# A change to a kernel

A Trainium2 kernel in Tile. Each change is traced through the code before it is run; then its result is given, and at the end why.

## The inputs

From the reference program:

~~~python
D_MODEL = 1024
BATCH = 1
SEQ = 256
DEPTH = 2
GRID_W = 64
CTX_LEN = 256
N_HEADS = 8
N_KV_HEADS = 2
HEAD_DIM = 128
Q_PER_KV = N_HEADS // N_KV_HEADS
ROPE_THETA = 10000.0
Q_BLOCK = 128
GLA_HEADS = 4
GLA_DK = D_MODEL // 2 // GLA_HEADS
GLA_DV = D_MODEL // GLA_HEADS
GLA_RANK = 16
GLA_TAU = 16.0
GLA_CHUNK = 64
CONV_CH = D_MODEL
CONV_WIDTH = 31
D_FF = -(-8 * D_MODEL // (3 * 256)) * 256
ALPHA = (2.0 * DEPTH) ** 0.25
BETA = (8.0 * DEPTH) ** -0.25
NORM_EPS = 1e-6
ATT_Q = N_HEADS * HEAD_DIM
ATT_KV = N_KV_HEADS * HEAD_DIM
GLA_K = GLA_HEADS * GLA_DK
GLA_V = GLA_HEADS * GLA_DV
N_BRANCH = 3
MEM_SPLITS = (ATT_KV, ATT_KV, GLA_K, GLA_V, 2 * GLA_RANK)
REST_SPLITS = (ATT_Q, GLA_K, GLA_V, 2 * CONV_CH, N_BRANCH * D_MODEL)
MEM_COLS = sum(MEM_SPLITS)
IN_COLS = MEM_COLS + sum(REST_SPLITS)
D_MIX = D_MODEL
N_MIXERS = 4
D_GROUP = D_MIX // N_MIXERS
MLA_HEADS = 4
MLA_Q_RANK = D_MODEL // 4
MLA_KV_RANK = D_MODEL // 8
MLA_NOPE = 64
MLA_ROPE = 32
CONV_WIDTH_2 = 3
def setup_inputs(seed=0):
    out = dict(first_inputs(seed))
    for name, value in second_inputs(seed + 1).items():
        if name != "x":
            out[name + "_2"] = value
    return out
def setup_inputs(seed=0):
    import zlib
    import numpy as np
    out = dict(_drawn_inputs(seed))
    spreads = {}
    factors = {'ctx': 4.276,
     'c_ctx': 3.286,
     'b_ada': 3.908,
     'q_norm': 38.585,
     'k_norm': 40.969,
     'gla_w_a2': 8.0,
     'gla_b_a': 5.518,
     'gla_norm': 58.639,
     'conv_b_dw': 8.0,
     'conv_ln_g': 35.425,
     'conv_ln_b': 30.262,
     'mla_q_norm_2': 3.652}
    for name, (base, spread) in spreads.items():
        noise = np.random.default_rng([zlib.crc32(name.encode()), seed]).standard_normal(out[name].shape)
        drawn = base * np.exp(spread * noise) if base else spread * noise
        out[name] = jnp.asarray(drawn.astype(out[name].dtype))
    for name, factor in factors.items():
        out[name] = (out[name] * factor).astype(out[name].dtype)
    return out
~~~

## The kernel

This version passes the check below. Parts that the changes do not touch are left out, as marked.

~~~python
import math
from contextlib import ExitStack, contextmanager, nullcontext
import numpy as np
import concourse.bass as bass
import concourse.tile as tile
from concourse import mybir
F32 = mybir.dt.float32
F32R = mybir.dt.float32r
U32 = mybir.dt.uint32
AF = mybir.ActivationFunctionType
ALU = mybir.AluOpType
AX = mybir.AxisListType
PSUM = bass.MemoryType.PSUM
D = 1024
DFF = 2816
ALPHA = 4.0 ** 0.25
EPS = 1e-6
IN_OFF = {"k": 0, "v": 256, "kg": 512, "vg": 1024, "glr": 2048, "q": 2080, "qg": 3104, "r": 3616, "a": 4640,
          "g": 5664, "gate": 6688}
WP = -100
CRATE0 = 1.3
CRATE1 = 1.0
# ... lines 23 to 26 left out
CP = 600
# ... lines 28 to 33 left out
NW = 8
RP = 0
HP2 = 0
HPN = 2
LF = 1, 1
LG = 1, 1
GLE = 0, 1
LRATE = 1.4
VG = 0, 1
# ... lines 43 to 51 left out
HW = 1
HRATE = 1.5
NRATE0 = 2.0
NRATE1 = 2.5
ET = mybir.EngineType
OENG = {ET.PE, ET.SP, ET.Activation, ET.DVE, ET.Pool}
FI = 2
SPL = 0
IA = 1
SH1 = -2,-1
HP = 1
PACT = 0
PADA = 0
PADB = 0
# ... lines 66 to 68 left out
KM = 1
# ... lines 70 to 72 left out
ISS = 1
MPRI = 0
DEFER = 1
WP2 = -400
WM = 0
MW = 3
MV = 3
MODR = 2.0
# ... lines 81 to 86 left out
HF = 4
HG = 6
HH = 4
MRATE = 1.0
SRATE = 1.5
PRATE = 1.5
# ... lines 93 to 100 left out
GY = 1
LR1 = 1.0
PO = 6
PW5 = 3
HT = 1
WQ = 2
WF = 0
WQI = 1
WFI = 0
EVP = 7
RB = 0
MP = 4
P2 = 0
EVM = 1
LPF = 0
LPS = 1
LP2 = 0
MIDC = 3
LEVELS = (128, 64, 32, 16, 8, 4, 2, 1)
def _consts():
# ... lines 121 to 129 left out
    t = np.arange(256)
    ang = np.concatenate([(t // 64).astype(f)[:, None] * inv, (t % 64).astype(f)[:, None] * inv], axis=-1).astype(f)
    cos, sin = np.cos(ang).astype(f), np.sin(ang).astype(f)
    cc = np.repeat(cos, 2, axis=1)
    ss = np.repeat(sin, 2, axis=1)
    ss[:, 0::2] *= f(-1)
    rope1 = np.stack([cc.reshape(2, 128, 128), ss.reshape(2, 128, 128)], 0).transpose(2, 0, 1, 3).reshape(128, 512)
# ... lines 137 to 158 left out
    m = [(j // (2 * s) == i // (2 * s)) for s in (8, 4, 2, 1)] + [j == i]
    masks = np.concatenate(m, axis=1).astype(np.uint32)
    return {"cst": c, "rope1": rope1, "blk2": b2, "swa": swa, "masks": masks}
class Act:
    def __init__(self, hi, lo, hp=None, lp=None, hl=None):
        self.hi, self.lo, self.hp, self.lp, self.hl = hi, lo, hp, lp, hl
    def cols(self, a, b):
        return Act([x[:, a:b] for x in self.hi], [x[:, a:b] for x in self.lo])
    def ks(self, a, b):
        return Act(self.hi[a:b], self.lo[a:b])
class Pair:
    def __init__(self, *parts):
        self.parts = parts
class Builder:
    NU = 71
    def __init__(self, ctx, tc, ins, out, dbg=None, stop=None):
# ... lines 175 to 187 left out
        P = lambda **k: ctx.enter_context(tc.tile_pool(**k))
# ... lines 189 to 197 left out
    def nm(self, p):
        self.n += 1
        return f"{p}{self.n}"
    def u(self, shape=(128, 512), dt=F32, p="u"):
        return self.up.tile(list(shape), dt, tag="u", name=self.nm(p))
    def w(self, shape, p, tag="w"):
        return self.wp.tile(list(shape), F32, tag=tag, name=self.nm(p), bufs=NW)
    def small(self, n=8, p="s"):
        return self.sp.tile([128, 8], F32, tag="s", name=self.nm(p))[:, 0:n]
    def mmp(self, shape=(128, 512), p="pm"):
        return self.pm.tile(list(shape), F32, tag="pm", name=self.nm(p))
    def psp(self, shape=(128, 512), p="ps"):
        return self.ps.tile(list(shape), F32, tag="ps", name=self.nm(p))
    @contextmanager
    def pri(self, d):
        tc = self.tc
        p = tc.cur_priority
        q = max(0, p + d)
        tc.cur_priority = q
        yield
        tc.cur_priority = p + (tc.cur_priority - q)
    def bg(self, lane, gens, rate=1.0):
        l = self.lanes.setdefault(lane, [[], rate, 0.0])
        l[0].extend(gens)
        l[1] = rate
    def step(self, l):
        while l[0]:
            try:
                next(l[0][0])
                return
            except StopIteration:
                l[0].pop(0)
    def tick(self):
        for l in self.lanes.values():
            if l[0]:
                l[2] += l[1]
                while l[2] >= 1.0:
                    l[2] -= 1.0
                    self.step(l)
    @staticmethod
    def pipe(n, *stages):
        for t in range(n + len(stages) - 1):
            for k in reversed(range(len(stages))):
                if 0 <= t - k < n:
                    stages[k](t - k)
            yield
    def run(self, gen):
        for _ in gen:
            pass
    def flush(self, *lanes):
        ls = [self.lanes[k] for k in lanes if k in self.lanes]
        while any(l[0] for l in ls):
            for l in ls:
                self.step(l)
    def tt(self, out, a, b, op, eng=None):
        return (eng or self.nc.vector).tensor_tensor(out=out, in0=a, in1=b, op=op)
    def stt(self, out, a, s, b, op0, op1):
        return self.nc.vector.scalar_tensor_tensor(out=out, in0=a, scalar=s, in1=b, op0=op0, op1=op1)
    def ts(self, out, a, s1, s2=None, op0=ALU.mult, op1=None, eng=None):
        kw = {} if op1 is None else {"op1": op1}
        return (eng or self.nc.vector).tensor_scalar(out=out, in0=a, scalar1=s1, scalar2=s2, op0=op0, **kw)
    def act(self, out, a, func=AF.Copy, **kw):
        self.last_act = self.nc.scalar.activation(out, a, func, **kw)
    def split(self, src, hi, lo, scale=None):
        if scale is None:
            self.nc.scalar.copy(hi, src)
            self.tt(lo, src, hi.bitcast(F32), ALU.subtract)
        else:
            self.act(hi, src, AF.Copy, scale=scale)
            self.stt(lo, src, scale, hi.bitcast(F32), ALU.mult, ALU.subtract)
    def rstd(self, ss, n, mul):
        t = self.small(n)
        self.ts(t, ss, mul, EPS, ALU.mult, ALU.add)
        r = self.small(n)
        self.tt(r, t, self.mhalf[:, 0:n], ALU.pow, self.nc.gpsimd)
        return r
    def uh(self, T, p):
        if T == 512:
            return self.u((128, 512), F32, p)
        t = self.spare.pop(p, None)
        if t is not None:
            return t[:, 1, :]
        t = self.spare[p] = self.u((128, 2, 256), F32, p)
        return t[:, 0, :]
# ... lines 282 to 295 left out
    def act_pairs(self, nk):
        hl = [self.u((128, 512), F32R, "hl") for _ in range(nk)]
        return Act([t[:, 0:256] for t in hl], [t[:, 256:512] for t in hl], hl=hl)
    def bcast_row(self, row):
        t = self.u((128, row.shape[-1]), F32, "bc")
        self.nc.sync.dma_start(t, row.partition_broadcast(128))
        return t
    def load_raw(self, w, r0, nk, c0, nc_):
        t = self.rp.tile([128, nk, nc_], F32, tag="raw", name=self.nm("raw"))
        src = w[r0 : r0 + 128 * nk, c0 : c0 + nc_].rearrange("(k p) c -> p k c", p=128)
        if self.behind:
            with self.tc.issue_after(self.behind.ins):
                self.nc.sync.dma_start(t, src)
        else:
            self.nc.sync.dma_start(t, src)
        return t
    def wsplit(self, src, shape, pri=None):
        hi = self.hp.tile(list(shape), F32R, tag="whi", name=self.nm("whi"))
        lo = self.lp.tile(list(shape), F32R, tag="wlo", name=self.nm("wlo"))
        self.nsplit += 1
        with self.pri(self.wpri if pri is None else pri):
            self.nc.scalar.copy(hi, src)
            on_pool = self.pool_lo and self.nsplit % self.pool_lo == 0
            after = self.lo_behind.pop() if self.lo_behind else None
            with self.tc.issue_after(after.ins) if after else nullcontext():
                self.tt(lo, src, hi.bitcast(F32), ALU.subtract, self.nc.gpsimd if on_pool else None)
        return hi, lo
    def fm(self, w, c0, ncols, nk=8):
        raw = None
        for m in range(ncols // 128):
            if m % 2 == 0:
                raw = self.load_raw(w, 0, nk, c0 + m * 128, min(256, ncols - m * 128))
            o = (m % 2) * 128
            yield self.wsplit(raw[:, :, o : o + 128], (128, nk, 128))
# ... lines 330 to 344 left out
    def proj_fm(self, w, c0, ncols, a, T, fm=None, done=(), wide=False):
        for p in done:
            yield p
            self.tick()
        for W in fm or self.fm(w, c0, ncols):
            p = self.mmp((128, 512 if wide else T))
            self.mm_fm(p[0 : W[0].shape[2]], W, a)
            yield p
            self.tick()
# ... lines 354 to 407 left out
    def mm_tm(self, p, a, t, kk, W, first, last):
        if isinstance(a, Pair):
            a, t = a.parts[t // 2], t % 2
        hi, lo = W
        sl = slice(t * 128, t * 128 + 128)
        f = self.nc.tensor.matmul
        f(p, lhsT=a.hi[kk][:, sl], rhs=hi, start=first, stop=False)
        f(p, lhsT=a.hi[kk][:, sl], rhs=lo, start=False, stop=False)
        return f(p, lhsT=a.lo[kk][:, sl], rhs=hi, start=False, stop=last)
# ... lines 417 to 467 left out
    def hooked(self, ins):
        if self.hook:
            f, self.hook = self.hook, None
            self.lo_after = ins
            f()
            self.lo_after = None
    def setup(self):
        nc, I = self.nc, self.I
        self.cst = self.cp.tile([128, 387], F32, name="cst")
# ... lines 477 to 479 left out
        sb = self.cp.tile([128, 256], F32R, name="selb")
        nc.vector.tensor_copy(sb, self.cst[:, 130:386])
        self.selb = [sb[:, 128 * s : 128 * s + 128] for s in range(2)]
        self.lorow = self.cst[:, 386:387]
        self.mhalf = self.cp.tile([128, 8], F32, name="mhalf")
        nc.vector.memset(self.mhalf, -0.5)
        self.onesk = self.cp.tile([128, 4], F32, name="onesk")
        nc.vector.memset(self.onesk[:, 0:1], 1.0)
        self.ones_d = self.cp.tile([128, 128], F32, name="ones_d")
        nc.vector.memset(self.ones_d, 1.0 / D)
        cr = self.u((128, 512), F32, "crow")
        nc.sync.dma_start(cr[0:8, 0:128], I["c_ctx"].rearrange("(k p) -> k p", p=128))
# ... lines 492 to 496 left out
        self.cT = self.cp.tile([128, 8, 32], F32, name="cT")
        nc.vector.memset(self.cT, 0.0)
        for s, hh in ((0, h), (1, h2)):
            self.ts(hh, pc[:, 8 * s : 8 * s + 8], 0.5)
            t = self.small(8)
            self.act(t, hh, AF.Tanh)
            self.stt(self.cT[:, :, s], t, 1.0, hh, ALU.add, ALU.mult)
        nc.vector.tensor_copy(self.cT[:, :, 2:4], self.cT[:, :, 0:2])
        self.x = {}
        self.modT = self.cp.tile([128, 2, 4, 8, 2], F32, name="modT")
        self.gate_rows = {}
    def tabs0(self):
        nc, I = self.nc, self.I
        rw = lambda n: I[n].rearrange("l (j p) -> (l j) p", p=128)
        self.vt0 = self.vectab("vt0", [rw("conv_b_dw"), rw("conv_ln_g"), rw("conv_ln_b"),
                                       I["gla_b_a"].rearrange("l d (j p) -> (l d j) p", p=128), rw("gla_norm")])
        self.vt0h = self.cp.tile([128, 68], F32, name="vt0h")
        self.ts(self.vt0h, self.vt0, 0.5)
        self.vt0n = self.cp.tile([128, 16], F32, name="vt0n")
        self.ts(self.vt0n, self.vt0[:, 48:64], -1.0)
        self.masks = self.cp.tile([128, 160], U32, name="masks")
        nc.sync.dma_start(self.masks, I["masks"])
        self.ptot = self.cp.tile([128, 2, 4], F32, name="ptot")
    def load_x(self):
        for s, nme in ((0, "ctx"), (1, "x")):
            for t in range(2):
                for hf in range(2):
                    tl = self.u((128, 512), F32, "x")
                    self.nc.sync.dma_start(tl, self.I[nme][0, t * 128 : t * 128 + 128, hf * 512 : hf * 512 + 512])
                    self.x[s, t, hf] = tl
    def vectab(self, name, specs):
        n = sum(a.shape[0] for a in specs)
        rows = self.u((128, 128), F32, "vr")
        o = 0
        for a in specs:
            self.nc.sync.dma_start(rows[o : o + a.shape[0], :], a)
            o += a.shape[0]
        p = self.psp((128, n))
        self.nc.tensor.transpose(p, rows[0:n, :], self.ident[0:n, 0:n])
        t = self.cp.tile([128, n], F32, name=name)
        self.nc.vector.tensor_copy(t, p)
        return t
    def ada_fns(self, l, parts, chunks=((0, 512), (512, 512)), psum=None):
# ... lines 540 to 543 left out
        def load(i):
            part, (c, n) = units[i]
            c0 = part * D + c
            b = self.u((128, 512), F32, "ab")
            nc.sync.dma_start(b[0:4, 0:n], I["b_ada"][l : l + 1, c0 : c0 + n].partition_broadcast(4))
            raws[i] = [], b
            m = 512 // n
            for k in range(0, 8, m):
                t = self.u((128, m, n), F32, "aw")
                nc.sync.dma_start(t, I["w_ada"][l, k * 128 : (k + m) * 128, c0 : c0 + n].rearrange("(k p) c -> p k c", p=128))
                raws[i][0].extend(t[:, j, :] for j in range(m))
# ... lines 555 to 573 left out
        def fin(i):
# ... lines 575 to 584 left out
            v = q.rearrange("p j (g c) -> p j c g", g=4)[:, :, 0:2, :]
            nc.vector.tensor_reduce(out=self.modT[:, l, slot, c // 128 : c // 128 + m, :], in_=v, axis=AX.X, op=ALU.add)
        return len(units), load, mm, fin
    def ada(self, l, parts, ahead=False):
        n, load, mm, fin = self.ada_fns(l, parts)
        for i in range(n + 1):
            if i < n:
                mm(i)
                if ahead and i + 1 < n:
                    load(i + 1)
                yield
            if i:
                fin(i - 1)
        yield
    def gates(self, l, part, streams):
        return {s: [self.gate_b(l, part, s, hf) for hf in range(2)] for s in streams}
    def gate_b(self, l, part, s, hf):
        p = self.psp()
        self.nc.tensor.matmul(p, lhsT=self.selb[s], rhs=self.gate_rows[l, part, hf], start=True, stop=True)
        g = self.u((128, 512), F32, "gb")
        self.act(g, p, AF.Copy, scale=1.0 / ALPHA)
        return g
    def bn(self, st, hf, x):
        self.nc.vector.bn_stats(st[:, hf, :], x)
    def stats_tile(self):
        return self.sp.tile([128, 2, 6], F32, tag="bn", name=self.nm("bn"), bufs=NW)
    def mean_rstd(self, st, eps=EPS):
        mv = self.small(2, "mv")
        self.nc.vector.bn_aggr(mv, st)
        return mv, self.rstd_of(mv[:, 1:2], None, eps)
    def rstd_of(self, v, mul, eps=EPS):
        e = self.small(1)
        if mul:
            self.ts(e, v, mul, eps, ALU.mult, ALU.add)
        else:
            self.ts(e, v, eps, None, ALU.add)
        r = self.small(1)
        self.tt(r, e, self.mhalf[:, 0:1], ALU.pow, self.nc.gpsimd)
        return r
# ... lines 624 to 637 left out
    def rms_tile(self, t, g):
        ss = self.small(2)
        for hf in range(2):
            j = self.u((128, 512), F32, "junk")
            self.act(j, self.x[1, t, hf], AF.Square, accum_out=ss[:, hf : hf + 1])
        s1 = self.small(1)
        self.tt(s1, ss[:, 0:1], ss[:, 1:2], ALU.add)
        r = self.rstd_of(s1, 1.0 / D)
        n = [self.u((128, 512), F32, "n") for _ in range(2)]
        ins = [self.stt(n[hf], self.x[1, t, hf], r, g[hf], ALU.mult, ALU.mult) for hf in range(2)]
        self.ns = [self.ns[-1], ins[1]]
        return n
    def to_T(self, nts, dst, c0, sc=None, sh=None, fast=True, k0=0, nk=8, ahead=0):
        nc = self.nc
        n = len(nts)
        W = 128 * n
# ... lines 654 to 656 left out
        def tr(i):
            p = self.psp((128, kk, W))
            for j in range(kk):
                k = k0 + kk * i + j
                for t in range(n):
                    nc.tensor.transpose(p[:, j, t * 128 : t * 128 + 128], nts[t][k // 4][:, (k % 4) * 128 : (k % 4) * 128 + 128], self.ident)
            st[i] = p
# ... lines 664 to 696 left out
        def lo(i):
            with self.tc.issue_after(behind.ins) if behind else nullcontext():
                low(i)
# ... lines 700 to 722 left out
    def mod_T(self, l, s, which, nts, a, c0, fast=True, k0=0, nk=8, ahead=0):
        m = self.modT
        return self.to_T(nts, a, c0, lambda k: m[:, l, 2 * which + 1, k, s : s + 1], lambda k: m[:, l, 2 * which, k, s : s + 1], fast, k0, nk, ahead)
    def post(self, l, part, w, r0, nk, a, streams, gname, bname, after, mid, gates=None, order=None, late=None, held=None):
# ... lines 727 to 766 left out
        def mid2():
            mid()
            with self.tc.issue_after(self.last_act.ins) if DEFER > 1 else nullcontext():
                for t2 in wait:
                    after(streams[tts[2] // 2], t2)
# ... lines 772 to 816 left out
    def headsT(self, tiles, h0):
        p = self.psp((128, 2, 256))
        for h in range(2):
            for t in range(2):
                self.nc.tensor.transpose(p[:, h, t * 128 : t * 128 + 128], tiles[t][:, h0 + h, :], self.ident)
        hl = [self.u((128, 2, 256), F32R, n) for n in ("hTh", "hTl")]
        self.split(p, *hl)
        return hl
    def attention(self, units, tm=False):
        nc = self.nc
        st = {}
        def norm(i):
            for j, (P, sm) in enumerate(st[i]):
                r = self.small(1)
                nc.vector.reciprocal(r, sm)
                if tm:
                    st[i][j] = P, r
                else:
                    self.act(P, P, AF.Copy, scale=r)
        def score(i):
            rows, _ = units[i]
            S = [self.psp((128, row[1] * 128)) for row in rows]
# ... lines 839 to 843 left out
            for s_, row, nm in zip(S, rows, nms):
                sink = row[3]
                if sink is None:
                    nc.vector.reduce_max(nm, s_, AX.X, negate=True)
                else:
                    nc.vector.reduce_max(nm, s_, AX.X)
                    self.ts(nm, nm, sink, -1.0, ALU.max, ALU.mult)
            for s_, row, nm in zip(S, rows, nms):
                P = self.w((128, row[1] * 128), "P")
# ... lines 853 to 860 left out
        def trans(i):
            if not tm:
                Ps, out = [P for P, _ in st[i]], []
                for j0 in range(0, Ps[0].shape[1] // 128, 2):
# ... lines 865 to 868 left out
                    hl = [self.wp.tile([128, 2, 2, 128], F32R, tag="w", name=self.nm("PT"), bufs=NW) for _ in range(2)]
# ... lines 870 to 881 left out
            for (_, r), pt in zip(st[i], pts):
                PT = self.w(pt.shape, "PT")
# ... lines 884 to 932 left out
                    def fin(po, h=h, sl=sl):
                        self.split(po, oact.hi[h][:, sl], oact.lo[h][:, sl])
                    units.append((rows, fin))
        return units
    def glr_w(self, w):
        raw = self.load_raw(w, 0, 8, IN_OFF["glr"], 32)
        W = self.wsplit(raw.unsqueeze(2).to_broadcast([128, 8, 3, 32]), (128, 8, 3, 32))
        yield [t.rearrange("p k a c -> p k (a c)") for t in W]
    def gla_logs(self, l, glrT, T, streams):
        nc, I = self.nc, self.I
        wa = []
        for d in range(2):
            w = self.u((128, 512), F32, "war")
            nc.vector.memset(w[0:96, :], 0.0)
            for i in range(3):
                nc.sync.dma_start(w[32 * i + 16 * d : 32 * i + 16 * d + 16, :], I["gla_w_a2"][l, d])
# ... lines 949 to 952 left out
        B = {(d, s, pr): self.u((128, 2, 256), F32, "B") for d in range(2) for s in streams for pr in range(2)}
        for d in range(2):
# ... lines 955 to 970 left out
            for h in range(4):
                for si, s in enumerate(streams):
                    gs, es_ = (x[h][:, si * 256 : si * 256 + 256] for x in (zs, es))
                    o = B[d, s, h // 2][:, h % 2, :]
                    if d == 0:
                        nc.vector.tensor_tensor_scan(out=o, data0=gs, data1=es_, initial=0.0, op0=ALU.add, op1=ALU.add)
                    else:
                        nc.vector.memset(o[:, 0:1], 0.0)
                        nc.vector.tensor_tensor_scan(out=o[:, 1:256], data0=gs[:, 0:255], data1=es_[:, 0:255], initial=0.0, op0=ALU.add, op1=ALU.add)
                        self.stt(self.ptot[:, s, h : h + 1], gs[:, 255:256], o[:, 255:256], es_[:, 255:256], ALU.add, ALU.add)
            yield
# ... lines 982 to 987 left out
        def A(i):
            d, pr = units[i]
            e = self.u((128, 2, 256), F32, "ek")
            b = self.B[d, 0, pr]
            if d == 0:
                self.tt(e, b[:, :, 255:256].to_broadcast([128, 2, 256]), b, ALU.subtract, nc.gpsimd)
                self.act(e, e, AF.Exp, scale=-1.0 / 16)
            else:
                self.act(e, b, AF.Exp, scale=-1.0 / 16)
            self.tt(e, e, kg[0, pr], ALU.mult)
            tmp[i] = e
        def T(i):
            e = tmp[i]
            pt = self.psp((128, 2, 2, 128))
            for h in range(2):
                for t in range(2):
                    nc.tensor.transpose(pt[:, h, t, :], e[:, h, t * 128 : t * 128 + 128], self.ident)
            kt = self.u((128, 2, 2, 128), F32, "kt")
            nc.scalar.copy(kt, pt)
            tmp[i] = kt
        def S(i):
            d, pr = units[i]
            kt = tmp.pop(i)
            p = self.psp((128, 2, 256))
            for h in range(2):
                for t in range(2):
                    nc.tensor.matmul(p[:, h, :], lhsT=kt[:, h, t, :], rhs=vg[0, t, pr][:, h * 256 : h * 256 + 256],
                                     start=(t == 0), stop=(t == 1))
            st = self.u((128, 2, 256), F32, "st")
            nc.scalar.copy(st, p)
            self.st[d, pr] = st
        return self.pipe(4, A, T, S)
    def gla_scores(self, xs, kg, qg, A):
# ... lines 1021 to 1023 left out
        def expo(i):
# ... lines 1025 to 1027 left out
            B, X = self.B[0, s, pr].rearrange("p a b -> p (a b)"), self.B[1, s, pr].rearrange("p a b -> p (a b)")
# ... lines 1029 to 1043 left out
        def mul(i):
            s, pr, lv = units[i]
            Kf, Qf = kg[s, pr].rearrange("p a b -> p (a b)"), qg[s, pr].rearrange("p a b -> p (a b)")
            if lv:
                eq, ek = e[i]
                self.tt(eq, eq, Qf, ALU.mult)
                self.tt(ek, ek, Kf, ALU.mult)
            else:
                eq = self.u((128, 512), F32, "q2")
                self.ts(eq, Qf, 2.0)
                e[i] = eq, Kf
        def mm(i):
# ... lines 1056 to 1085 left out
            if lv == 16:
                nc.vector.tensor_copy(a32, p)
                return
            mi = {8: 0, 4: 1, 2: 2, 1: 3, 0: 4}[lv]
            mk = self.masks[:, mi * 32 : mi * 32 + 32].unsqueeze(1).to_broadcast([128, 4, 32])
            nc.vector.copy_predicated(a32, mk, p)
            if lv == 0:
                for t in range(2):
# ... lines 1094 to 1134 left out
        def scale(i):
            po, r = tmp[i]
            o = self.u((128, 2, 256), F32, "o")
            self.ts(o[:, 0, :], po[:, 0, :], r[:, 0:1])
            self.act(o[:, 1, :], po[:, 1, :], AF.Copy, scale=r[:, 1:2])
            tmp[i] = o
        def fin(i):
            s, pr, h = units[i]
            o = tmp.pop(i)
            pt = self.psp((128, 2, 256))
            for dv in range(2):
                for it in range(2):
                    nc.tensor.transpose(pt[:, dv, it * 128 : it * 128 + 128], o[:, it, dv * 128 : dv * 128 + 128], self.ident)
            put(s, 2 * (2 * pr + h), pt, [self.vt0h[:, 64 + 2 * l + dv : 65 + 2 * l + dv] for dv in range(2)])
        def end(i):
            s, pr, h = units[i]
            done(s, 2 * (2 * pr + h))
        return self.pipe(len(units), init, mm, scale, fin, end)
    def colsum(self, out, sq):
        for t in range(2):
            for j in range(2):
                self.nc.tensor.matmul(out[:, t : t + 1], lhsT=sq[:, j, t * 128 : t * 128 + 128], rhs=self.onesk[:, 0:1],
                                      start=(j == 0), stop=(j == 1))
    def bcast_cols(self, r, n):
        p = self.psp((128, n * 128))
        for t in range(n):
            self.nc.tensor.matmul(p[:, t * 128 : t * 128 + 128], lhsT=r[:, t : t + 1].to_broadcast([128, 128]), rhs=self.ident,
                                  start=True, stop=True)
        return p
    def conv_taps(self, l):
# ... lines 1165 to 1173 left out
        t = self.cp.tile([128, 8, 31], F32, tag="cw", name=self.nm("cw"))
# ... lines 1175 to 1207 left out
        def sub(j):
            self.tt(acc[j], acc[j], pm, ALU.subtract)
            q = self.u((128, T), F32, "csq")
            self.act(q, acc[j], AF.Square)
            e = j % 2
            if e in qs:
                self.tt(qs[e], qs[e], q, ALU.add, nc.gpsimd if e else None)
            else:
                qs[e] = q
# ... lines 1217 to 1230 left out
        def scale(j):
            z = acc[j]
            g, b = (self.vt0h[:, o + 8 * l + j : o + 8 * l + j + 1] for o in (16, 32))
            self.stt(z, z, g, rb, ALU.mult, ALU.mult)
            ts[j] = self.u((128, T), F32, "ct")
            self.act(ts[j], z, AF.Tanh, bias=b)
            self.act(z, z, AF.Identity, bias=b)
        def silu(j):
            z = acc[j]
            self.stt(z, ts.pop(j), 1.0, z, ALU.add, ALU.mult)
            nc.scalar.copy(oact.hi[j], z)
        def low(j):
            self.tt(oact.lo[j], acc[j], oact.hi[j].bitcast(F32), ALU.subtract)
        yield from self.pipe(8, scale, silu, low)
    def opening(self, a, ws):
        nc = self.nc
        pool_lo, self.pool_lo = self.pool_lo, 0
        with self.tc.manual_schedule(engines=OENG):
            self.load_x()
            ada = [self.ada_fns(0, (1, 0), ((256 * q, 256),)) for q in range(4)]
            raws = [self.rp.tile([128, 8, 256], F32, tag="raw", name=self.nm("raw")) for _ in ws]
# ... lines 1252 to 1258 left out
            def tr(k):
                pt[k] = self.psp((128, 4, 128))
                for t in range(4):
                    nc.tensor.transpose(pt[k][:, t, :], nts[t // 2][t % 2][k // 4][:, (k % 4) * 128 : (k % 4) * 128 + 128], self.ident)
                pt[k] = pt[k].rearrange("p a b -> p (a b)")
            def ev(k):
                p, f = pt.pop(k), self.u((128, 512), F32, "hf")
                for s in range(2):
                    c = slice(256 * s, 256 * s + 256)
                    self.ts(f[:, c], p[:, c], m[:, 0, 1, k, s : s + 1], m[:, 0, 0, k, s : s + 1], ALU.mult, ALU.add)
                nc.scalar.copy(a.hi[k], f)
                self.tt(a.lo[k], f, a.hi[k].bitcast(F32), ALU.subtract, nc.gpsimd if k % 2 and k < EVP else None)
            def split(q):
                hi = self.hp.tile([128, 2, 2, 256], F32R, tag="whi", name=self.nm("whi"))
                lo = self.lp.tile([128, 2, 2, 256], F32R, tag="wlo", name=self.nm("wlo"))
                for i, raw in enumerate(raws):
                    r = raw[:, 2 * q : 2 * q + 2, :]
                    nc.scalar.copy(hi[:, i], r)
                    self.tt(lo[:, i], r, hi[:, i].bitcast(F32), ALU.subtract, nc.gpsimd if i else None)
                return hi, lo
            def bulk(W, k):
                for i in range(2):
                    for j in range(2):
                        x, y = (t[:, i, k % 2 : k % 2 + 1, 128 * j : 128 * j + 128] for t in W)
                        self.mm_fm(ps[i][j], (x, y), a.ks(k, k + 1), 1, k == 0, k == 7)
            def mm(q, i):
                ada[q][2](i)
            def fin(q):
                ada[q][3](0), ada[q][3](1)
# ... lines 1288 to 1291 left out
            W = split(0)
            ev(0), ev(1)
            for q in range(4):
# ... lines 1295 to 1304 left out
                if q < 3:
                    ev(2 * q + 2), ev(2 * q + 3)
                    W = W2
        self.pool_lo = pool_lo
        return ps
    def mixer(self, l, a, xs, start):
        nc, I = self.nc, self.I
        w = I["w_in"][l]
        both = (0, 1)
        T = 256 * len(xs)
# ... lines 1315 to 1349 left out
        def kv(t, h, p):
            s, t2 = t // 2, t % 2
            self.split(p[:, 256:512], *(x[:, t2, :] for x in v[s]))
            kn[s, t2] = self.norm_heads(p, 2, "k", s, t2)
        self.proj_tm([(w, 0, IN_OFF["k"], 512)], 8, a, range(4), kv)
        kT, qT = {}, {}
        def heads(dst, key, tiles, h0, wait):
            for _ in range(wait):
                yield
            dst[key] = self.headsT(tiles, h0)
            yield
# ... lines 1361 to 1363 left out
            def qc(t, h, p, hf=hf):
                s, t2 = xs[t // 2], t % 2
                qn[s, t2] = self.norm_heads(p, 4, "q", s, t2)
                if t2 == 1:
                    ts = [qn.pop((s, i)) for i in range(2)]
                    self.bg("heads", [heads(qT, (s, 2 * hf + pr), ts, 2 * pr, 0 if pr else HW) for pr in range(2)], HRATE)
            self.proj_tm([(w, 0, IN_OFF["q"] + 512 * hf, 512)], 8, ar, range(T // 128), qc)
        oatt = self.act_alloc(8, T)
        def att():
            while self.lanes["heads"][0]:
                yield
            yield from self.attention(self.attn_units(xs, qT, kT, v, oatt, co))
# ... lines 1376 to 1378 left out
        vg = {}
        glrT = self.u((128, 512), F32R, "glrT")
        for p in self.proj_fm(None, 0, 0, a, 512, self.glr_w(w)):
            nc.scalar.copy(glrT[0:96, :], p[0:96, :])
            self.tt(glrT[32:64, :], p[32:64, :], glrT[32:64, :].bitcast(F32), ALU.subtract)
        for h, p in enumerate(self.proj_fm(w, IN_OFF["kg"], 512, a, 512)):
            for s in both:
                nc.scalar.copy(kg[s, h // 2][:, h % 2, :], p[:, s * 256 : s * 256 + 256])
        for h, p in enumerate(self.proj_fm(w, IN_OFF["qg"], 512, ar, T)):
            for s in xs:
                self.act(qg[s, h // 2][:, h % 2, :], p[:, co[s] : co[s] + 256], AF.Copy, scale=128.0 ** -0.5)
        macc = [None] * 8
        def merge(bi, wname, oact, pre=0, lanes=(), then=None):
            gi = self.proj_fm(w, IN_OFF["gate"] + bi * D, D, ar, T)
            gts = []
            def gate():
                t = self.uh(T, "mt")
                self.act(t, next(gi), AF.Tanh, scale=0.5)
                gts.append(t)
            for _ in range(pre):
                gate()
            self.flush(*lanes)
            if callable(oact):
                oact = oact()
            if then:
                then()
            yi = self.proj_fm(I[wname][l], 0, D, oact, T)
            for m in range(8):
                if m >= pre and m % 2 == 0:
                    gate(), gate()
                t, py = gts[m], next(yi)
                self.stt(t, t, 1.0, py, ALU.add, ALU.mult)
                if macc[m] is None:
                    macc[m] = t
                else:
                    self.tt(macc[m], macc[m], t, ALU.add, nc.gpsimd if MP >> (2 * l + bi % 2) & 1 else None)
            self.run(gi), self.run(yi)
        def vproj():
            for hf in range(2):
                def vc(t, h, p, hf=hf):
                    tl = self.u((128, 512), F32, "vg")
                    nc.scalar.copy(tl, p)
                    vg[t // 2, t % 2, hf] = tl
                self.proj_tm([(w, 0, IN_OFF["vg"] + 512 * hf, 512)], 8, a, range(4), vc)
        logs = lambda: self.bg("gla", [self.gla_logs(l, glrT, 512, both)], (LRATE, LR1)[l])
        if GLE[l]:
            logs()
        if VG[l]:
            vproj()
        merge(0, "w_att_o", oatt, PRE0[l], ("heads", "att"), None if GLE[l] else logs)
        oatt = kT = qT = None
        self.flush("gla", "conv")
        self.pool_lo = (PLO0, PLO1)[l][1]
        ocv = self.act_alloc(8, T)
        A = {}
        self.bg("conv", [self.conv_norm(l, acc, csum, ocv, T)], (NRATE0, NRATE1)[l])
        self.bg("gla", [self.gla_scores(xs, kg, qg, A)], (GRATE0, GRATE1)[l] * len(xs))
        acc = glu = csum = None
        merge(2, "w_conv_o", ocv, PRE2[l], ("conv",))
        ocv = None
        if not VG[l]:
            vproj()
        rs, on = [], {}
        og = Act([None] * 8, [None] * 8)
        def put(s, m, pt, gains):
            c = slice(co[s], co[s] + 256)
            early = m + 1 >= len(rs)
            if early:
                on[s, m] = self.u((128, 2, 256), F32, "on")
            for dv in range(2):
                if early and dv:
                    self.act(on[s, m][:, dv, :], pt[:, dv, :], AF.Copy, scale=gains[dv])
                elif early:
                    self.ts(on[s, m][:, dv, :], pt[:, dv, :], gains[dv])
                else:
                    self.stt(rs[m + dv][:, c], pt[:, dv, :], gains[dv], rs[m + dv][:, c], ALU.mult, ALU.mult)
        def done(s, m):
            if s == xs[-1] and m + 1 < len(rs):
                late(m)
                ogsplit(m)
        def late(m):
            for s in xs:
                if (s, m) in on:
                    o = on.pop((s, m))
                    for dv in range(2):
                        r = rs[m + dv][:, co[s] : co[s] + 256]
                        self.tt(r, r, o[:, dv, :], ALU.mult)
        def ogsplit(m):
            if T == 512:
                for j in (m, m + 1):
                    og.hi[j], og.lo[j] = self.u((128, 512), F32R, "hi"), self.u((128, 512), F32R, "lo")
                    self.split(rs[j], og.hi[j], og.lo[j])
                    rs[j] = None
            else:
                hi, lo = self.u((128, 2, 256), F32R, "hi"), self.u((128, 2, 256), F32R, "lo")
                self.split(rp[m // 2], hi, lo)
                for j in range(2):
                    og.hi[m + j], og.lo[m + j] = hi[:, j, :], lo[:, j, :]
                rs[m] = rs[m + 1] = rp[m // 2] = None
        def gated():
            for m in range(0, 8, 2):
                if og.hi[m] is None:
                    late(m)
                    ogsplit(m)
            return og
        rp = []
        self.bg("gla", [self.gla_states(kg, vg), self.gla_out(l, xs, qg, vg, A, put, done)], 1.0)
        if l == 0:
            self.bg("ada", [self.ada(0, (2, 5))], AD0)
        for m, p in enumerate(self.proj_fm(w, IN_OFF["r"], D, ar, T)):
            if T == 512:
                r = self.u((128, 512), F32, "rt")
            else:
                if m % 2 == 0:
                    rp.append(self.u((128, 2, 256), F32, "rt"))
                r = rp[-1][:, m % 2, :]
            self.act(r, p, AF.Tanh, scale=0.5)
            self.stt(r, r, 1.0, p, ALU.add, ALU.mult)
            rs.append(r)
        if l == 1:
            if PO:
                self.oheld = {}
                wo = I["w_out"][l]
                self.bg("pre", [self.prehold([(wo, 0, 512 * h, 512) for h in range(2)], PW5, PO, 8 - PO, self.oheld)])
            self.first_ffn(I["w_ff_gate"][l], 0, I["w_ff_up"][l], 0)
        elif PH1:
            self.bg("pre", [self.prehold([(I["w_out"][l], 0, 512, 512)], PW1)])
        merge(1, "w_gla_o", gated, PRE1[l], ("gla",))
        rs = rp = on = og = kg = qg = vg = A = None
        self.B = self.st = None
        self.pool_lo = 0
        mo = self.act_alloc(8, T)
        for m in range(8):
            self.act(mo.hi[m], macc[m], AF.Copy, scale=0.5)
            self.stt(mo.lo[m], macc[m], 0.5, mo.hi[m].bitcast(F32), ALU.mult, ALU.subtract)
        self.flush("ada")
        return mo
    def first_ffn(self, wg, cg, wu, cu):
        self.bg("pre", [self.prehold([(wg, 0, cg, 256), (wu, 0, cu, 256)], PW2)])
    def ffn_up(self, wg, cg, wu, cu, m0, m1, a, T, mid=None, at=None):
        nc = self.nc
        g = self.act_alloc(m1 - m0, T)
        done = 0
        n = (m1 - m0) * 128
        if mid and T == 512:
            self.pool_lo = HP
            gi, ui = self.head([(wg, cg + m0 * 128, n, 2), (wu, cu + m0 * 128, n, HT)], a, T, [(0, T // 2), (T // 2, T)], mid)
            self.pool_lo = 0
        else:
            if mid:
                done = 2
                fs = {}
                def first(t, h, p):
                    if h == 0:
                        fs[t] = self.u((128, 256), F32, "f0")
                        th = self.u((128, 256), F32, "ft")
                        self.act(th, p, AF.Tanh, scale=0.5)
                        self.stt(fs[t], th, 1.0, p, ALU.add, ALU.mult)
                    else:
                        self.tt(fs[t], fs[t], p, ALU.mult)
                def turn():
                    yield
                    p = self.psp((128, 2, 256))
                    for j in range(2):
                        for t in range(2):
                            nc.tensor.transpose(p[:, j, 128 * t : 128 * t + 128], fs[t][:, 128 * j : 128 * j + 128], self.ident)
                    self.split(p, g.hp[0], g.lp[0], 0.5)
                    yield
                self.proj_tm(self.fspecs, 8, a, range(2), first, 8, between=lambda: mid(1), held=self.fheld)
                self.fheld = None
                self.bg("turn", [turn()])
                self.pool_lo = HP2
                self.lo_behind = [self.ns[WFI]] * WF
            o = (m0 + done) * 128
            n -= done * 128
            gi, ui = (self.proj_fm(x, c + o, n, a, T, wide=bool(a.hl)) for x, c in ((wg, cg), (wu, cu)))
        def both(p):
            if not a.hl:
                return p
            t = self.u((128, T), F32, "fs")
            nc.vector.tensor_reduce(out=t, in_=p.rearrange("p (h t) -> p t h", h=2), axis=AX.X, op=ALU.add)
            return t
        for m in range(done, m1 - m0, 2):
            if m == done + HPN:
                self.pool_lo = 0
            if at and m == m1 - m0 - 6:
                at()
            ts = []
            for j in range(2):
                pg = both(next(gi))
                t, t2 = self.u((128, T), F32, "ft"), self.u((128, T), F32, "fg")
                self.act(t, pg, AF.Tanh, scale=0.5)
                self.stt(t2, t, 1.0, pg, ALU.add, ALU.mult)
                ts.append(t2)
            for j in range(2):
                self.tt(ts[j], ts[j], both(next(ui)), ALU.mult)
                self.split(ts[j], g.hi[m + j], g.lo[m + j], 0.5)
        self.run(gi), self.run(ui)
        return g
    def layer1(self, l):
        I = self.I
        xs = (0, 1) if l == 0 else (1,)
        T = 256 * len(xs)
        if l == 0:
            a = self.act_alloc(8, 512)
            start = lambda ws: self.opening(a, ws)
        else:
            a, start = self.a1, None
        mo = self.mixer(l, a, xs, start)
        a = self.a1 = None
        if l == 0:
            self.load_x()
        a = self.act_pairs(8) if T == 256 else self.act_alloc(8, T)
        nts = {}
        wg, wu, wd = I["w_ff_gate"][l], I["w_ff_up"][l], I["w_ff_down"][l]
        def norm(s, t):
            nts[s, t] = self.ln_tile(s, t, (s, t) == last)
        last = (1, 1)
        if T == 512:
            part = lambda s: self.mod_T(l, s, 1, [nts.pop((s, t)) for t in range(2)], a, 256 * s, s == 1 or F0)
        else:
            part = lambda t: self.mod_T(l, 1, 1, [nts.pop((1, t))], a, 128 * t, t == 1)
        late = lambda: self.flush("pre")
        self.post(l, 2, I["w_out"][l], 0, 8, mo, xs, "ln1_g", "ln1_b", norm, lambda: self.run(part(0)),
                  late=late, held=self.oheld if l and PO else None)
        self.oheld = None
        mo = None
        mid = lambda i: self.run(part(1))
        if self.stop == "post1":
            mid(1)
            return
        if l == 0:
            self.bg("ada", [self.ada(1, (1, 0, 4, 3, 2, 5))], AD1)
        if T == 512:
            g = self.ffn_up(wg, 0, wu, 0, 0, 12, a, T, mid)
            gates = self.gates(l, 5, xs)
            for hf in range(2):
                def c(t, h, p, hf=hf):
                    z, x = self.u((128, 512), F32, "z"), self.x[t // 2, t % 2, hf]
                    self.tt(z, p, gates[t // 2][hf], ALU.mult)
                    self.tt(x, z, x, ALU.add, self.nc.gpsimd)
                self.proj_tm([(wd, 0, hf * 512, 512)], 12, g, range(4), c)
            pre = lambda: self.bg("pre", [self.prehold([(wd, 12 * 128, 512, 512)], PW3, 8, 2)])
            g = self.ffn_up(wg, 0, wu, 0, 12, 22, a, T, None, pre if PH2 else None)
            self.flush("ada")
            self.a1 = Pair(self.act_alloc(8, 256), self.act_alloc(8, 256))
            part1 = lambda s: self.mod_T(1, s, 0, [nts.pop((s, t)) for t in range(2)], self.a1.parts[s], 0, False)
            last = (0, 0)
            self.post(l, 5, wd, 12 * 128, 10, g, xs, "ln2_g", "ln2_b", lambda s, t: norm(s, t) if s else None, lambda: self.run(part1(1)), gates, [2, 3, 0, 1], late)
            def ctx():
                for t in range(2):
                    for _ in range(MW):
                        yield
                    norm(0, t)
                for _ in range(MV):
                    yield
                yield from part1(0)
            self.bg("mod", [ctx()], MODR)
        else:
            self.block2_tabs()
            g = self.ffn_up(wg, 0, wu, 0, 0, 22, a, T, mid, lambda: self.first2(0))
            self.rms_next("attn_norm_2", 0)
            self.post(l, 5, wd, 0, 22, g, xs, "ln2_g", "ln2_b", lambda s, t: self.rms_after(t), lambda: self.run(self.rms_part(0)),
                      late=lambda: self.flush("pre"))
    def block2_tabs(self):
        nc, I = self.nc, self.I
        rw = lambda n: I[n].rearrange("l (j p) -> (l j) p", p=128)
        self.vt1 = self.vectab("vt1", [rw("mix_norm_2"), rw("mla_q_norm_2"), rw("mla_kv_norm_2"), rw("pool_scale_2"),
                                       I["conv_w_2"].rearrange("l k (j p) -> (l k j) p", p=128)])
        self.b2 = self.u((128, 512), F32, "b2")
        nc.sync.dma_start(self.b2, I["blk2"])
        self.swat = []
        for i in range(2):
            t = self.u((128, 512), F32, "swat")
            nc.sync.dma_start(t, I["swa"][:, 512 * i : 512 * i + 512])
            self.swat.append(t)
    def rms_next(self, name, l):
        self.rg = [self.bcast_row(self.I[name][l : l + 1, hf * 512 : hf * 512 + 512]) for hf in range(2)]
        self.ra = self.act_pairs(8)
        self.rn = {}
    def rms_after(self, t):
        self.rn[t] = self.rms_tile(t, self.rg)
    def rms_part(self, t):
        return self.to_T([self.rn.pop(t)], self.ra, 128 * t)
    def out_tile(self, t):
        for hf, o in enumerate(self.rms_tile(t, self.rg)):
            self.nc.sync.dma_start(self.out[0, t * 128 : t * 128 + 128, hf * 512 : hf * 512 + 512], o)
    def rope2(self, src, dst, nh, t):
        c = self.b2[:, 16 * t : 16 * t + 16].unsqueeze(1).to_broadcast([128, nh, 16])
        s = self.b2[:, 32 + 16 * t : 48 + 16 * t].unsqueeze(1).to_broadcast([128, nh, 16])
        tmp = self.u((128, 4, 64), F32, "r2")
        x1, x2 = src[:, :, 0:16], src[:, :, 16:32]
        self.tt(tmp[:, 0:nh, 0:16], x1, c, ALU.mult)
        self.tt(tmp[:, 0:nh, 16:32], x2, s, ALU.mult)
        self.tt(tmp[:, 0:nh, 32:48], x1, s, ALU.mult)
        self.tt(tmp[:, 0:nh, 48:64], x2, c, ALU.mult)
        self.tt(dst[:, :, 0:16], tmp[:, 0:nh, 0:16], tmp[:, 0:nh, 16:32], ALU.subtract)
        self.tt(dst[:, :, 16:32], tmp[:, 0:nh, 32:48], tmp[:, 0:nh, 48:64], ALU.add)
    def mla_norm(self, t, p, cn, rk):
        nc = self.nc
        ss = self.small(2)
        for i, (o, n) in enumerate(((0, 256), (256, 128))):
            j = self.u((128, 256), F32, "junk")
            self.act(j[:, 0:n], p[:, o : o + n], AF.Square, scale=(1.0 / n) ** 0.5, accum_out=ss[:, i : i + 1])
        r = self.rstd(ss, 2, 1.0)
        rk[t] = self.u((128, 1, 32), F32, "rk")
        self.rope2(p[:, 384:416].unsqueeze(1), rk[t], 1, t)
        cn[t] = self.u((128, 384), F32, "cn")
        self.ts(cn[t][:, 0:256], p[:, 0:256], r[:, 0:1])
        self.ts(cn[t][:, 256:384], p[:, 256:384], r[:, 1:2])
    def mla(self, l, cn, rks, ya):
        nc, I = self.nc, self.I
        wq = [self.u((128, 512), F32, "wq") for _ in range(2)]
        nc.sync.dma_start(wq[0][:, 0:384], I["w_uq_2"][l, 0:128, :])
        nc.sync.dma_start(wq[1][:, 0:384], I["w_uq_2"][l, 128:256, :])
        wkv = self.u((128, 512), F32, "wkv")
        nc.sync.dma_start(wkv, I["w_ukv_2"][l])
        pT = self.psp((128, 2, 256))
        pT2 = self.psp((128, 256))
        for t in range(2):
            for k in range(2):
                nc.tensor.transpose(pT[:, k, t * 128 : t * 128 + 128], cn[t][:, k * 128 : k * 128 + 128], self.ident)
            nc.tensor.transpose(pT2[:, t * 128 : t * 128 + 128], cn[t][:, 256:384], self.ident)
        cq = self.u((128, 2, 256), F32, "cqT")
        ck = self.u((128, 256), F32, "ckT")
        for k in range(2):
            self.ts(cq[:, k, :], pT[:, k, :], self.vt1[:, 16 + 2 * l + k : 17 + 2 * l + k])
        self.ts(ck, pT2, self.vt1[:, 20 + l : 21 + l])
        yield
        q, k, v, pqs, pks = [], [], [], [], []
        for t in range(2):
            sl = slice(t * 128, t * 128 + 128)
            pq = self.psp((128, 4, 96))
            for kk in range(2):
                nc.tensor.matmul(pq.rearrange("p a b -> p (a b)"), lhsT=cq[:, kk, sl], rhs=wq[kk][:, 0:384], start=(kk == 0), stop=(kk == 1))
            pk = self.psp((128, 4, 128))
            nc.tensor.matmul(pk.rearrange("p a b -> p (a b)"), lhsT=ck[:, sl], rhs=wkv, start=True, stop=True)
            qt = self.u((128, 4, 96), F32, "q2")
            nc.scalar.copy(qt[:, :, 0:64], pq[:, :, 0:64])
            self.rope2(pq[:, :, 64:96], qt[:, :, 64:96], 4, t)
            kt = self.u((128, 4, 96), F32, "k2")
            nc.scalar.copy(kt[:, :, 0:64], pk[:, :, 0:64])
            vt = self.u((128, 4, 64), F32, "v2")
            nc.scalar.copy(vt, pk[:, :, 64:128])
            nc.vector.tensor_copy(kt[:, :, 64:96], rks[t].to_broadcast([128, 4, 32]))
            q.append(qt), k.append(kt), v.append(vt)
            yield
        qT, kT = [], []
        for src, dst in ((q, qT), (k, kT)):
            for pr in range(2):
                p = self.psp((128, 2, 256))
                for h in range(2):
                    for t in range(2):
                        nc.tensor.transpose(p[0:96, h, t * 128 : t * 128 + 128], src[t][:, 2 * pr + h, :], self.ident)
                o = self.u((128, 2, 256), F32, "qT2")
                if src is q:
                    self.act(o[0:96], p[0:96], AF.Copy, scale=1.0 / math.sqrt(96))
                else:
                    nc.scalar.copy(o[0:96], p[0:96])
                dst.append(o)
        yield
# ... lines 1740 to 1753 left out
    def head_out(self, y, h):
        return lambda q, po, r: self.act(y[:, q, 64 * h : 64 * h + 64], po, AF.Copy, scale=r)
    def swa(self, l, qs, kT, v, yd):
        nc = self.nc
        sk = self.cp.tile([128, 4], F32, tag="sk", name=self.nm("sk"))
# ... lines 1759 to 1808 left out
    def conv2(self, l, fb, y):
        gb, gc, uc = fb
        self.tt(gc, gc, uc, ALU.mult)
        for j in range(2):
            z, o = gc[:, j, :], y[:, j, :]
            cc = [self.vt1[:, 26 + 6 * l + 2 * k + j : 27 + 6 * l + 2 * k + j] for k in range(3)]
            self.ts(o, z, cc[2])
            self.stt(o[:, 1:], z[:, 0:255], cc[1], o[:, 1:], ALU.mult, ALU.add)
            self.stt(o[:, 2:], z[:, 0:254], cc[0], o[:, 2:], ALU.mult, ALU.add)
            yield
        self.tt(y, y, gb, ALU.mult)
    def pool2(self, l, up, y):
        nc = self.nc
        pw = self.u((128, 2, 128), F32, "pw")
        nc.vector.memset(pw, 0.0)
        for g in range(4):
            o = 64 * (g % 2)
# ... lines 1826 to 1828 left out
        for g in range(4):
            nx = self.u((128, 2, 256), F32, "w2")
            nc.vector.tensor_copy(nx[:, :, 0:sh], cur[:, :, 0:sh])
            self.tt(nx[:, :, sh:256], cur[:, :, sh:256], cur[:, :, 0 : 256 - sh], ALU.add)
            r = slice(64 * (g % 2), 64 * (g % 2) + 64)
            nc.vector.tensor_copy(pl[r, g // 2, :], nx[r, g // 2, :])
            cur, sh = nx, sh * 2
            if g % 2:
# ... lines 1837 to 1848 left out
    def first2(self, l):
        w = self.I["w_in_2"][l]
        self.bg("pre", [self.prehold([(w, 0, 0, 416), (w, 0, 1696, 256)], PW4)])
# ... lines 1852 to 1859 left out
        def first(t, h, p):
            if h == 0:
                self.mla_norm(t, p, cn, rk)
            else:
                ks[t], v[t] = self.u((128, 128), F32, "ks"), self.u((128, 128), F32, "vs")
                nc.scalar.copy(ks[t], p[:, 0:128])
                nc.scalar.copy(v[t], p[:, 128:256])
        self.proj_tm(self.fspecs, 8, a, range(2), first, 8, between=lambda: self.run(self.rms_part(1)), held=self.fheld)
# ... lines 1868 to 1891 left out
        def parts(c0, ts):
            for m, p in enumerate(self.proj_fm(w, c0, 256 * len(ts), a, 256)):
                nc.scalar.copy(ts[m // 2][:, m % 2, :], p)
# ... lines 1895 to 1898 left out
        def res(after):
            def c(t, hf, p):
                x = self.x[1, t, hf]
                self.hooked(self.tt(x, p, x, ALU.add))
                if hf == 1:
                    after(t)
            return c
        def late():
            self.flush("conv2", "mla")
            self.flush("pre")
# ... lines 1909 to 1921 left out
    def build(self):
        nc, I = self.nc, self.I
        self.setup()
        self.bg("ada", [self.ada(0, (4, 3), True)], AD2)
        self.layer1(0)
        if self.stop:
            return
        self.layer1(1)
        self.layer2(0)
        self.layer2(1)
_INS = ["x", "c", "ctx", "c_ctx", "w_ada", "b_ada", "w_in", "q_norm", "k_norm", "w_att_o", "gla_w_a2", "gla_b_a", "gla_norm",
# ... lines 1933 to 1936 left out
def kernel(**inputs):
# ... lines 1938 to 1943 left out
    for name, a in feed.items():
        arrays[f"in_{name}_dram"] = a
        aps[name] = nc.dram_tensor(f"in_{name}_dram", a.shape, mybir.dt.from_np(a.dtype), kind="ExternalInput").ap()
    out = nc.dram_tensor("out_0_dram", (1, 256, D), F32, kind="ExternalOutput").ap()
# ... lines 1948 to 1952 left out
~~~

## The check

Each version is built for the chip and then run in the instruction-level simulator with its race detector on. The run must end, and the outputs must be finite and agree with the reference within bounds. A version can fail by a data race, a semaphore race, a deadlock, NaN or inf, wrong values, a read of memory that it has not written, or a refusal by the build. The simulator fills memory that was never written with NaN and refuses most reads of bytes that still belong to an earlier tile. Tile gives a tile its slot at its first write; tiles of one tag take their slots in the order in which the code first writes them, while other ready work may be reordered; a deadlock over slots is found when the kernel is built.

## Change 1, to the kernel above

~~~diff
--- before.py
+++ after.py
@@ -1556,7 +1556,8 @@
             if not a.hl:
                 return p
             t = self.u((128, T), F32, "fs")
-            nc.vector.tensor_reduce(out=t, in_=p.rearrange("p (h t) -> p t h", h=2), axis=AX.X, op=ALU.add)
+            nc.scalar.copy(t, p[:, 256:512])
+            self.tt(t, p[:, 0:256], t, ALU.add)
             return t
         for m in range(done, m1 - m0, 2):
             if m == done + HPN:
~~~

### Trace

1. The single hunk is in `both` inside `ffn_up`. It removes one `tensor_reduce` on the Vector engine, which wrote `t` from the PSUM tile `p`. It adds `nc.scalar.copy(t, p[:, 256:512])` and `self.tt(t, p[:, 0:256], t, ALU.add)`. The buffers are `p` (pool tag `pm`, one bank) and `t` (pool tag `u`, name "fs"). No tag, shape, slot count or tile call changes, and no explicit semaphore is involved.

2. When does the branch run? `if not a.hl: return p` skips it unless `a` comes from `act_pairs`. In `layer1`, `a = self.act_pairs(8) if T == 256 else self.act_alloc(8, T)`. Layer 0 has T = 512 and calls `act_alloc`, whose body is left out; the old code's `(h t)` view with h=2 and a T-wide output would need 1024 columns there, so the passing kernel cannot enter the branch with T = 512. Layer 1 has T = 256 and `hl=hl`, so it enters. Calls made from `layer2` are partly left out.

3. Shapes: `gi, ui` are built with `wide=bool(a.hl)`, so `proj_fm` takes `self.mmp((128, 512 if wide else T))`. Thus `p` is 128 x 512 fp32, 2048 bytes, exactly one bank. `p[:, 256:512]` and `p[:, 0:256]` are both 128 x 256, as is `t = self.u((128, T), F32, "fs")`. No index goes out of bounds.

4. Is it the same sum? The old view `"p (h t) -> p t h", h=2` put element (h, t) at column 256h + t and added over h. For t = 0 it added columns 0 and 256; for t = 255, columns 255 and 511. The new pair gives p[0] + p[256] and p[255] + p[511]. A two-term fp32 add has the same value in either operand order, and copying fp32 to fp32 rounds nothing. The values match.

5. Are all bytes of `p` written? `mm_fm` is left out, but the removed reduction read all 512 columns of all 128 partitions. The new reads cover exactly that set, so they ask for no new byte.

6. Operand legality: ScalarE reads PSUM and writes SBUF, which is allowed. The add has one PSUM input and one SBUF input; the Trainium skill's PSUM page limits a VectorE instruction to one PSUM tensor input, and this has one. With a single SBUF input, the two-quadrant hang condition does not arise.

7. Does the in-place add damage its input? Output and `in1` are the identical `t`, same start and step, so each element is read before its own result replaces it. The 2-port modes need a single source with everything in SBUF, so the split-half hazard does not apply to `tensor_tensor` with a PSUM input.

8. Can ScalarE and VectorE meet in one bank? The skill says two engines reading the same bank and quadrant collide. Here the add reads `t`, which the copy writes, a read after write across engines; Tile emits that wait on the copy's completion, so the two reads of `p` cannot overlap. TensorE's next use of that `pm` slot depends on the release of `p`, which follows all its accessors, the copy now included.

9. First trip, m = done = 2 with `mid` present: j=0 `next(gi)`, copy, add, then `self.act(t, pg, AF.Tanh, scale=0.5)` on the sum and `stt` with `pg`. These reads of `t` in SBUF wait on the add. j=1 repeats. Then the up side: `self.tt(ts[j], ts[j], both(next(ui)), ALU.mult)`, whose argument is evaluated first, so copy and add precede it. Its two SBUF inputs are full 128-partition tiles starting at partition 0. A middle trip, m = 10, and the last, m = 20, are the same.

10. Does the extra ScalarE work close a slot cycle? "fs" gets its slot at the copy instead of the reduce, at the same place in the sequence of `u` first writes: before "ft" and "fg" on the gate side. The copy waits for `p`'s matmuls, its turn among the `u` first writes and a free `u` slot, as the reduce did. ScalarE's later Tanh needs the add, which needs this earlier copy; the dependence runs forward in code order. Weight splits on ScalarE feed earlier or later matmuls, and an earlier `wsplit` precedes this `p` in code order too.

11. Side state: `post` uses `self.last_act.ins` under DEFER > 1, and DEFER is 1. The new call is `nc.scalar.copy`, not `self.act`, so `last_act` is unchanged anyway. `lo_behind` uses `self.ns`, untouched. `bass.MemoryType.PSUM` readers of `p` elsewhere: none in this loop besides `both`.

12. Weighing: the riskiest new access is ScalarE reading the bank that VectorE then reads. It is closed by `self.tt(t, p[:, 0:256], t, ALU.add)`, which depends on the copy's output. Values, shapes and slot order are preserved. The forecast is a pass.

Verdict before the run: it passes the check (chance of passing: 95 in 100).

### Result

The version passed the check. It also gave the right result on a Trainium2 chip.

## Why change 1 passed

A near version was refused by the build:

~~~text
AssertionError: tensor_tensor: in0 and in1 cannot both be in PSUM; an instruction reads at most one non-scalar input from PSUM (copy one to SBUF first)
  line 1639, in layer1: g = self.ffn_up(wg, 0, wu, 0, 0, 22, a, T, mid, lambda: self.first2(0))
  line 1568, in ffn_up: pg = both(next(gi))
  line 1559, in both: self.tt(t, p[:, 0:256], p[:, 256:512], ALU.add)
  line 253, in tt: return (eng or self.nc.vector).tensor_tensor(out=out, in0=a, in1=b, op=op)
~~~

From that version to this one:

~~~diff
--- before.py
+++ after.py
@@ -1557,5 +1557,6 @@
                 return p
             t = self.u((128, T), F32, "fs")
-            self.tt(t, p[:, 0:256], p[:, 256:512], ALU.add)
+            nc.scalar.copy(t, p[:, 256:512])
+            self.tt(t, p[:, 0:256], t, ALU.add)
             return t
         for m in range(done, m1 - m0, 2):
~~~

The easiest break is the operand rule for PSUM. `p` comes from `self.mmp`, so it is PSUM, and both halves to be summed lie in it. The build's rule, from the message, is that `in0 and in1 cannot both be in PSUM`. The near version wrote `self.tt(t, p[:, 0:256], p[:, 256:512], ALU.add)` and was refused at exactly that call. The PSUM page agrees: VectorE takes at most one tensor input from PSUM, and given two the chip reads the second as zeros with no error.

Here `nc.scalar.copy(t, p[:, 256:512])` moves the second half into `t`, which `self.u` takes from the pool that holds the SBUF work tiles. The add `self.tt(t, p[:, 0:256], t, ALU.add)` then has one PSUM and one SBUF input.

Three further points hold. The add reads `t`, which the copy writes, so Tile makes it wait and the two engines' reads of one bank do not overlap. The operands are columns t and 256 + t, the pair the removed `tensor_reduce` summed through `"p (h t) -> p t h"`. The output is exactly the same view as `in1`, so the in-place add reads each element before replacing it. The simulator check and the chip run both gave the right result.

The trace in hindsight. The forecast was right. Step 6 decided it: one PSUM input and one SBUF input for the add, the very rule the near version broke. Step 8 closed the bank collision through the dependence on `t`, and step 4 the values. The loop `range(done, m1 - m0, 2)` with 2 and 22 does end at 20, as step 9 has it. Step 2 leaned on `act_alloc`, left out, for T = 512, but supported it by the 1024 columns the old view would need. Step 5 rested on the removed read, since `mm_fm` is left out. Step 10's slot argument was reasoned without the pool sizes; the clean build settles that no slot deadlock arises.

To carry over. When a reduction over two halves of a PSUM tile becomes a two-input VectorE add, check that at most one tensor input is still in PSUM. If ScalarE copies the other half out, check that the add reads that copy, so the two reads of the bank are ordered.
